# A change to a kernel

A Trainium2 kernel in raw Bass. Each change is traced through the code before it is run; then its result is given, and at the end why.

## The inputs

From the reference program:

~~~python
D_MODEL = 1024
BATCH = 1
SEQ = 512
DEPTH = 2
N_MIXERS = 2
HEAD_DIM = 128
N_MAIN_HEADS = 12
N_MEM_HEADS = 4
N_MEM = 256
INNER = (N_MAIN_HEADS + N_MEM_HEADS) * HEAD_DIM
MAIN_W = N_MAIN_HEADS * HEAD_DIM
MEM_W = N_MEM_HEADS * HEAD_DIM
RET_KEY_DIM = HEAD_DIM // 2
BLOCK_Q = 128
RET_CHUNK = 128
ROPE_BASE = 10000.0
EPS = 1e-6
NEG = -1e30
FOX_IN = 3 * MAIN_W + N_MAIN_HEADS + MEM_W + INNER
RET_IN = 2 * N_MAIN_HEADS * RET_KEY_DIM + MAIN_W + MEM_W + INNER
N_FOX = len(range(0, DEPTH, N_MIXERS))
N_RET = len(range(1, DEPTH, N_MIXERS))
DEPTH_2 = 1
GRID_W = 64
CTX_LEN = 256
D_HYENA = 512
D_GLA = D_MODEL - D_HYENA
GLA_HEADS = 4
GLA_DK = D_GLA // 2
GLA_DV = D_GLA
GLA_HEAD_DK = GLA_DK // GLA_HEADS
GLA_HEAD_DV = GLA_DV // GLA_HEADS
GATE_RANK = 16
GATE_NORMALIZER = 16.0
GLA_CHUNK = 64
SHORT_CONV = 3
FILTER_EMB = 33
FILTER_BANDS = (FILTER_EMB - 1) // 2
FILTER_HIDDEN = 64
FAST_DECAY_PCT = 0.3
SLOW_DECAY_PCT = 1.5
DECAY_TARGET = 1e-2
D_FF = 4 * D_MODEL
def setup_inputs(seed=0):
    out = dict(first_inputs(seed))
    for name, value in second_inputs(seed + 1).items():
        if name != "x":
            out[name + "_2"] = value
    return out
def setup_inputs(seed=0):
    import zlib
    import numpy as np
    out = dict(_drawn_inputs(seed))
    spreads = {}
    factors = {'mem_norm_g': 8.0,
     'ctx_2': 3.322,
     'c_ctx_2': 4.573,
     'conv_b_2': 4.389,
     'gk_w_fwd_2': 3.048,
     'gk_b_fwd_2': 8.0,
     'gk_w_bwd_2': 4.036,
     'gk_b_bwd_2': 8.0,
     'gla_norm_2': 8.0,
     'norm_mlp_2': 3.795}
    for name, (base, spread) in spreads.items():
        noise = np.random.default_rng([zlib.crc32(name.encode()), seed]).standard_normal(out[name].shape)
        drawn = base * np.exp(spread * noise) if base else spread * noise
        out[name] = __import__('jax').numpy.asarray(drawn.astype(out[name].dtype))
    for name, factor in factors.items():
        out[name] = (out[name] * factor).astype(out[name].dtype)
    return out
~~~

## The kernel

This version passes the check below. Parts that the changes do not touch are left out, as marked.

~~~python
import math
from contextlib import ExitStack
import numpy as np
import concourse.bass as bass
from concourse import mybir
ALU = mybir.AluOpType
ACT = mybir.ActivationFunctionType
AX = mybir.AxisListType
F32 = mybir.dt.float32
F32R = mybir.dt.float32r
BF16 = mybir.dt.bfloat16
U32 = mybir.dt.uint32
KB = 1024
BASE = 16640
NRAW, NW = 5, 3
# ... lines 16 to 36 left out
def weight_plan():
# ... lines 38 to 87 left out
    for n, kh in OUT2:
        pair("out2", 4 * kh, 4 * kh + 4, (256 * n,))
    for step in FF:
        if step[0] == "up":
            pair("up", 0, 8, (256 * step[1],), "s" if step[1] >= SEVEN else "w")
        else:
            pair("down", 4 * step[1], 4 * step[1] + 4, (256 * step[2],))
    return plan
PLAN = weight_plan()
# ... lines 97 to 103 stand in the diff
    def __init__(self):
        self.at, self.complete = {}, False
    def __call__(self, *name):
        return self.at[name] if self.complete else self.at.get(name)
class Signal:
    def __init__(self, marks, sem, by=1):
# ... lines 110 to 115 left out
    def also(self, *name):
        self.marks.at[name] = self, self.n
    def last(self):
        return self, self.n
# ... lines 120 to 122 left out
    def wait_ge(self, *marks):
        for m in marks:
            if m and self.seen.get(m[0], 0) < m[1]:
                self.seen[m[0]] = m[1]
                self.eng.wait_ge(m[0].sem, m[1])
class Tally:
    def wait_ge(self, *a):
        pass
    def then_inc(self, *a):
        pass
# ... lines 133 to 185 left out
def build(nc, a, out, stack):
    done = Marks()
# ... lines 188 to 192 left out
    def at(name, shape, kb, dt=F32, extra=0):
        return nc.alloc_sbuf_tensor_at(name, shape, dt, offset=BASE + int(kb * KB) + extra)
    by_pe, by_dve, by_act, by_pool = (signal(n) for n in ("tensor_done", "vector_done", "scalar_done", "gpsimd_done"))
# ... lines 196 to 203 left out
    psum = stack.enter_context(nc.psum_tensor("banks", [128, 8, 512], F32))
    bank = [psum[:, i, :] for i in range(8)]
# ... lines 206 to 208 left out
    X = at("X", [128, 8, T], 44)
    HH = at("HH", [128, 8, T], 60, F32R)
    HL = at("HL", [128, 8, T], 76, F32R)
# ... lines 212 to 227 left out
    eps, mod, modc = small["eps"], small["mod"], small["modc"]
    one = eps[:, 1:2]
# ... lines 230 to 255 left out
    sums = nc.dram_tensor("sums_dram", (12, T), F32, kind="Internal").ap()
# ... lines 257 to 300 left out
    FIRST_UP = [i for i, w in enumerate(PLAN) if w[1] == "up"][0]
    E = [at("E%d" % j, [128, T], C0 + 34 + 2 * j) for j in range(2)]
    WS = at("WS", [128, 2, 1024], 156)
    SH_, SL_ = at("SH", [128, NS, 1024], C0, F32R), at("SL", [128, NS, 1024], C0 + 12, F32R)
    XW, XS = at("XW", [128, 8, T], 140), [at("XS%d" % n, [128, 2, 2, 256], C0 + 26 + 8 * n) for n in range(2)]
    XSH, XSL = at("XSH", [128, 2, 4, 2, 256], 124, F32R), at("XSL", [128, 2, 4, 2, 256], 140, F32R)
    PS = at("PS", [128, 4, 256], C0 + 26)
# ... lines 308 to 319 stand in the diff
        return raw[:, i % NRAW, :].rearrange("p (k n) -> p k n", k=8)[:, :, 0:32]
    OFF = {0: 0, 1: T, 3: 896, 2: 1024}
    BK = {0: 2, 1: 3, 3: 3, 2: 4}
    OFF_L = {0: 0, 1: T, 2: 896}
    BK_Q = {3: 2, 2: 3, 0: 3, 1: 4}
    OFF_Q = {3: 0, 2: 0, 0: 384, 1: 0}
    OFF_S = {3: 0, 2: T, 0: 896, 1: 1024}
# ... lines 327 to 332 stand in the diff
    turns = {}
    def temp(*name):
        return (T1, T2)[turns[name] % 2]
    def temp_free(*name):
        return done("temp", turns[name] - 2) if turns[name] > 2 else None
    def tensor(pe):
        free = {i: () for i in range(8)}
        def mm(dst, w, x, start, stop):
            return pe.eng.matmul(dst, w, x, start=start, stop=stop, skip_group_check=True)
        def turn(dst, x):
            return pe.eng.transpose(dst, x, ident[:, :])
        def fold(acc, g, n, h):
            b = 6 + h
            pe.wait_ge(done("ada", g, n), *free[b])
            for j in range(4):
                i = turn(bank[b][:, 128 * j:128 * j + 128], ada_acc[acc][:, 512 * h + 128 * j:512 * h + 128 * j + 128])
            i.then_inc(*by_pe("ada turned", g, n, h))
            free[b] = (done("ada summed", g, n, h),)
# ... lines 351 to 354 left out
        def features(tag, xh, xl, kts, first, last, banks, u, hi=nothing, lo=nothing, by_k=False, hooks=None, kh=0, keep=False):
            w = halves_of(u, 4)
            if by_k:
                for k in range(4):
                    kk = kts[k]
                    for nt in range(2):
                        b, c = banks[nt], slice(128 * nt, 128 * nt + 128)
                        s0 = first and k == 0
                        pe.wait_ge(done("high", u), hi(kk), *(free[b] if s0 else ()))
                        mm(bank[b], w[0][:, k, c], xh[:, kk, :], s0, False)
                        pe.wait_ge(done("low", u))
                        mm(bank[b], w[1][:, k, c], xh[:, kk, :], False, False)
                    for nt in range(2):
                        b, c = banks[nt], slice(128 * nt, 128 * nt + 128)
                        pe.wait_ge(lo(kk))
                        i = mm(bank[b], w[0][:, k, c], xl[:, kk, :], False, last and k == 3)
                        if k == 3:
                            i.then_inc(*by_pe("half", tag, kh, nt))
                            by_pe.also("unit", tag, nt)
            for nt in range(0 if by_k else 2):
                b, c = banks[nt], slice(128 * nt, 128 * nt + 128)
                for k in range(4):
                    kk = kts[k]
                    s0 = first and k == 0
                    pe.wait_ge(done("high", u), hi(kk), *(free[b] if s0 else ()))
                    mm(bank[b], w[0][:, k, c], xh[:, kk, :], s0, False)
                    pe.wait_ge(lo(kk))
                    mm(bank[b], w[0][:, k, c], xl[:, kk, :], False, False)
                if hooks:
                    hooks.pop(0)()
                pe.wait_ge(done("low", u))
                for k in range(4):
                    i = mm(bank[b], w[1][:, k, c], xh[:, kts[k], :], False, last and k == 3)
                i.then_inc(*by_pe("half", tag, kh, nt))
                by_pe.also("unit", tag, nt)
                if nt == 1 and not keep:
                    by_pe.also("w free", u)
                if hooks:
                    hooks.pop(0)()
            if by_k and not keep:
                by_pe.also("w free", u)
            if last:
                for nt in range(2):
                    free[banks[nt]] = (done("kept", tag, nt),)
        def tokens(tag, xh, xl, n, kh, banks, u, lo=nothing, keep=False):
            w = halves_of(u, 4)
            for t in range(n):
                b = banks[t // 2]
                o = bank[b][:, 256 * (t % 2):256 * (t % 2) + 256]
                for k in range(4):
# ... lines 405 to 407 left out
                    pe.wait_ge(done("high", u), done("low", u), lo(kk), *(free[b] if s0 else ()))
# ... lines 409 to 428 left out
        def slot_128(tag, u, xh, xl, n, b, hi=nothing, lo=nothing):
            w = halves_of(u, 8)
            for k in range(8):
                pe.wait_ge(done("high", u), hi(k), *free[b])
# ... lines 433 to 435 left out
                pe.wait_ge(done("low", u))
# ... lines 437 to 439 left out
        def slot_gates(tag, u, xh, xl, n, b, hi=nothing, lo=nothing):
            w = halves_of(u, 8)[0]
            pe.wait_ge(done("high", u), done("low", u))
# ... lines 443 to 458 left out
        def mem_keys(l, j, b, beside=None):
            for kh in range(2):
                u = feed.take()
                w = halves_of(u, 4)
                for nt in range(2):
                    o, c = bank[b][:, 256 * nt:256 * nt + 256], slice(128 * nt, 128 * nt + 128)
                    for k in range(4):
                        kk = 4 * kh + k
                        s0 = kh == 0 and k == 0
                        pe.wait_ge(done("high", u), done("h", "mem", kk), *(free[b] if s0 else ()))
# ... lines 469 to 471 left out
                    pe.wait_ge(done("low", u))
# ... lines 473 to 537 left out
        pe.wait_ge(done("gates summed"), *free[6])
# ... lines 539 to 541 left out
        free[6] = (done("cq"),)
        def fox_scores(h):
            j = h % 2
            pe.wait_ge(done("q high", h // 2, j), done("k low", h // 2, j))
# ... lines 546 to 704 left out
        free[6] = (done("sum kept", "x2"),)
        pe.wait_ge(done("squared", "x2 gf"), *free[7])
        mm(bank[7], ones[:, :], ACC2[:, :], True, True).then_inc(*by_pe("sum", "x2 gf"))
        free[7] = (done("sum kept", "x2 gf"),)
# ... lines 709 to 717 left out
        free[4] = (done("even sum kept"),)
# ... lines 719 to 740 left out
        free[4] = (done("sum kept", "ctx"),)
# ... lines 742 to 895 left out
        def first_shift():
            pe.wait_ge(done("shift sums"), *free[7])
# ... lines 898 to 901 left out
        def out2(n, kh, hooks=None):
# ... lines 903 to 912 left out
        for n, kh in OUT2[3:]:
            out2(n, kh, [nothing, first_shift, nothing, nothing] if (n, kh) == (3, 1) else None)
        def first_scale():
# ... lines 916 to 918 left out
            mm(bank[6], ones[:, :], temp("last", "x3")[:, :], False, True).then_inc(*by_pe("sum", "x3"))
            by_pe.also("temp", turns["last", "x3"])
            free[6] = (done("sum kept", "x3"),)
        unit_f(("up", 0), (0, 1), *hi_lo("x3"), hooks=[nothing, first_scale, nothing, nothing])
        def seven(u):
            for kh in range(2):
                w = feed.take()
                high, low = blocks(wh[:, w % NW, :]), blocks(wl[:, w % NW, :])
                sums = [s[:, S_AT[w] % NS, :].rearrange("p (s q c) -> p s q c", s=4, q=2) for s in (SH_, SL_)]
                def of_w(j, i):
                    return high[:, j, :, i, :], low[:, j, :, i, :]
                def of_s(n):
                    return sums[0][:, n, :, :], sums[1][:, n, :, :]
                def of_x(j, h):
                    return [x[:, 4 * kh + 2 * j:4 * kh + 2 * j + 2, 256 * h:256 * h + 256] for x in (HH, HL)]
                def of_t(n):
                    return XSH[:, kh, n, :, :], XSL[:, kh, n, :, :]
                def product(b, c, a, x):
                    o, s0 = bank[b][:, 256 * c:256 * c + 256], kh == 0 and c == 0
                    for q in range(2):
                        mm(o, a[0][:, q, :], x[0][:, q, :], s0 and q == 0, False)
                        mm(o, a[0][:, q, :], x[1][:, q, :], False, False)
                    for q in range(2):
                        i = mm(o, a[1][:, q, :], x[0][:, q, :], False, kh == 1 and q == 1)
                    return i
# ... lines 944 to 957 stand in the diff
            for b in range(2, 6):
                free[b] = tuple(done("kept", ("up", u), j) for j in range(2))
        def up(u):
            if u >= SEVEN:
                seven(u)
            else:
                unit_f(("up", u), (2, 3) if u == 1 else (0, 1), *hi_lo("x4"), by_k=2 if u == 1 else 0)
# ... lines 965 to 971 stand in the diff
            b = END_BANKS[half][t]
            pe.wait_ge(*free[b], *((done("sums read"),) if b == 6 else ()))
            for k in range(4 * half, 4 * half + 4):
                pe.wait_ge(done("weighted", k))
                i = turn(bank[b][:, 128 * (k % 4):128 * (k % 4) + 128], XG[:, k, 128 * t:128 * t + 128])
            i.then_inc(*by_pe("turned out", t, half))
        pe.wait_ge(*free[6])
        for src, mark, last in ((ACC, done("squared", "x5"), False), (temp("last", "x5"), None, True)):
# ... lines 980 to 992 left out
    def vector(dve):
        eng = dve.eng
        tt, ts = eng.tensor_tensor, eng.tensor_scalar
        now = {"q read": None, "s read": None, "pt read": None, "nmx free": None, "z read": None, "v read": None}
        ada_last, ada_free, silu = {}, {}, []
        def stt(dst, x, s, y, op0, op1):
            return eng.scalar_tensor_tensor(out=dst, in0=x, scalar=s, in1=y, op0=op0, op1=op1)
        count = [0]
        def turn(*name):
            count[0] += 1
            turns[name] = count[0]
            return temp(*name)
        def temp_used(*name):
            by_dve.also("temp", turns[name])
        def split(i, u):
            if PLAN[i][0] == "s":
                v, q = S_AT[u], u % NW
                w, c = blocks(raw[:, i % NRAW, :]), blocks(psum[:, 6:8, :].rearrange("p b c -> p (b c)"))
                s = WS[:, v % 2, :].rearrange("p (s q c) -> p s q c", s=4, q=2)
                dve.wait_ge(done("copied", u), done("sums low", S_TILES[v - 2]) if v > 1 else done("l", "f", 0, 1))
# ... lines 1013 to 1017 left out
                tt(s[:, 3, :, :], c[:, 1, :, 0, :], s[:, 2, :, :], ALU.subtract).then_inc(*by_dve("summed", i))
                dve.wait_ge(done("high", u))
                tt(wl[:, q, :], psum[:, 6:8, :].rearrange("p b c -> p (b c)"), wh[:, q, :].bitcast(F32),
                   ALU.subtract).then_inc(*by_dve("low", u))
                by_dve.also("raw free", i)
            elif u in DVE_LOW:
                q = u % NW
                dve.wait_ge(done("high", u), done("w free", u - NW) if u >= NW else None)
                tt(wl[:, q, :], raw[:, i % NRAW, :], wh[:, q, :].bitcast(F32), ALU.subtract).then_inc(*by_dve("low", u))
                by_dve.also("raw free", i)
        def ada(i, g, k):
            for n, acc in enumerate(ada_targets(g)):
# ... lines 1030 to 1033 left out
                else:
                    dve.wait_ge(done("raw", i), ada_last[acc])
                    stt(ada_acc[acc][:, :], x, c[:, k:k + 1], ada_acc[acc][:, :], ALU.mult, ALU.add).then_inc(*by_dve())
# ... lines 1037 to 1040 left out
        def fold(acc, g, n, h):
            dst = (mod, modc)[n][:, 8 * g:8 * g + 8]
            dve.wait_ge(done("ada turned", g, n, h))
            eng.tensor_reduce(dst[:, 4 * h:4 * h + 4], bank[6 + h].rearrange("p (j q) -> p j q", j=4), AX.X,
                              ALU.add).then_inc(*by_dve("ada summed", g, n, h))
# ... lines 1046 to 1050 left out
        def add_square(tag, k, n, first=False, last=False, acc=ACC, free=None):
# ... lines 1052 to 1062 left out
        def scaled_low(tag, k, src, g, xh, xl):
            dve.wait_ge(done("h", tag, k))
            stt(xl[:, k, :], src[:, k, :], g, xh[:, k, :].bitcast(F32), ALU.mult, ALU.subtract).then_inc(*by_dve("l", tag, k))
        def store_q(tag, j, scale, rx):
            dve.wait_ge(done("unit", tag, j), done("scale", rx), now["q read"])
            stt(Qt[:, j, :], bank[j], -QSCALE, scale[:, :], ALU.mult, ALU.mult).then_inc(*by_dve("q", tag, j))
            by_dve.also("kept", tag, j)
        def gate_in(tag, j, dst, scale, rx):
# ... lines 1071 to 1074 left out
            stt(dst, t[:, :], 1.0, dst, ALU.add, ALU.mult).then_inc(*by_dve("gated", tag, j))
            temp_used("gate", tag, j)
        def gate_plain(tag, j, b, dst):
            t = turn("gate", tag, j)
            dve.wait_ge(done("tanh", tag, j), *wide)
            stt(dst, t[:, :], 1.0, bank[b], ALU.add, ALU.mult).then_inc(*by_dve("gated", tag, j))
# ... lines 1081 to 1103 left out
        def finish(l, tile, out, gate, gated, b):
            t = turn("out", l, tile)
            dve.wait_ge(out, gated)
            dve.wait_ge(temp_free("out", l, tile))
            stt(t[:, :], bank[b], 0.5, gate, ALU.mult, ALU.mult).then_inc(*by_dve("z used", l, tile))
# ... lines 1109 to 1117 left out
        def mem_keep(l, j, b):
            dve.wait_ge(done("unit", ("km", l, j), 0), done("scale", "mem"))
            tt(km[l][:, 2 * j:2 * j + 2, :], bank[b].rearrange("p (n t) -> p n t", n=2),
               RM[:, 0:1, :].to_broadcast([128, 2, 256]), ALU.mult).then_inc(*by_dve("kept", ("km", l, j), 0))
# ... lines 1122 to 1165 left out
        eng.tensor_tensor_scan(CT[:, :], ones[:, 0:1].to_broadcast([128, T]), CB[:, :], 0.0, ALU.mult,
                               ALU.add).then_inc(*by_dve("gates summed"))
# ... lines 1168 to 1419 left out
        def normed(tag, src, gain, scale, n, bias, xh, xl):
            def low(k):
# ... lines 1422 to 1481 left out
        def product(ft, banks):
            even_c, odd_c, even_s, odd_s = (bank[b] for b in banks)
            kec, koc, kes, kos = (KS[:, 4 * ft + n, :] for n in range(4))
            dve.wait_ge(*(done("spectrum kept", ft, n) for n in range(4)), done("even sum kept"), done("even sum"))
            for n, parts in ((2, ((even_c, kes, 0), (even_s, kec, 2), (odd_c, kos, 1), (odd_s, koc, 3))),
                             (3, ((even_c, kos, 0), (even_s, koc, 2), (odd_c, kes, 1), (odd_s, kec, 3))),
                             (0, ((even_c, kec, 0), (odd_c, koc, 1), (even_s, kes, 2), (odd_s, kos, 3))),
                             (1, ((even_c, koc, 0), (odd_c, kec, 1), (even_s, kos, 2), (odd_s, kes, 3)))):
                y, made, t = Y[:, 4 * ft + n, :], [], []
                for i, (b, k, from_phase) in enumerate(parts):
                    if i == 2 and n % 2 == 0:
                        dve.wait_ge(*made)
                        tt(y, y, t[0], ALU.add).then_inc(*by_dve("y half", ft, n))
                    dve.wait_ge(done("spectrum", "u", ft, from_phase))
                    if i == 0:
                        x = y
                    else:
                        tm[0] += 1
                        q = tm[0] % 4
                        x = TM[q][:, :]
                        t.append(x)
                        dve.wait_ge(tm_free.get(q))
                        tm_free[q] = done("y half", ft, n) if i == 1 else done("y made", ft, n) if i == 2 else None
                    tt(x, b, k, ALU.mult).then_inc(*by_dve("times", ft, n, i))
                    made.append(by_dve.last())
                if n == 1:
                    by_dve.also("product", ft)
                if ft == 0 and n == 0:
                    dve.wait_ge(*made[2:], done("y made", 0, 2))
                    tt(Y[0:1, 2, :], t[1][0:1, :], t[2][0:1, :], ALU.subtract).then_inc(*by_dve("y", 0, 2))
                dve.wait_ge(by_dve.last())
                tt(t[1], t[1], t[2], ALU.add).then_inc(*by_dve())
                if ft == 0 and n == 1:
                    dve.wait_ge(by_dve.last(), done("y made", 0, 3))
                    eng.tensor_copy(Y[0:1, 3, :], t[1][0:1, :]).then_inc(*by_dve("y", 0, 3))
                if ft == 0 and n < 2:
                    dve.wait_ge(by_dve.last())
                    eng.memset(t[1][0:1, :], 0.0).then_inc(*by_dve())
                by_dve.also("times summed", ft, n)
# ... lines 1521 to 1531 left out
        def hyena_out(c):
            t = turn("hyena", c)
            dve.wait_ge(done("inverse kept", c))
            stt(t[:, :], UT[:, c, :], P("hb", c), t[:, :], ALU.mult, ALU.add).then_inc(*by_dve())
# ... lines 1536 to 1560 left out
        eng.tensor_copy(kT[:, 1, :], bank[1]).then_inc(*by_dve("kept", ("gk", 0), 1))
# ... lines 1562 to 1600 left out
        def gla_norm(i, h, banks):
# ... lines 1602 to 1606 left out
            dve.wait_ge(by_dve.last(), temp_free("g out", i, h))
            stt(t[:, :], bank[4 + h], 0.5, RH[h][:, :], ALU.mult, ALU.mult).then_inc(*by_dve("g out", i, h))
# ... lines 1609 to 1627 left out
        for kh in range(2):
# ... lines 1629 to 1658 left out
        for k in range(8):
# ... lines 1660 to 1662 left out
            else:
                dve.wait_ge(by_dve.last())
                stt(WA[:, :], x, sh, WA[:, :], ALU.mult, ALU.add).then_inc(*by_dve())
        by_dve.also("shift sums")
        def out2_keep(n):
            for j in range(2):
                t, b = 2 * n + j, OUT_BANKS[n][j]
                dve.wait_ge(done("unit", ("out2", n), j), done("x2 scaled"))
                stt(X[:, t, :], bank[b], mod[:, 16 + t:17 + t], X[:, t, :], ALU.mult, ALU.add).then_inc(*by_dve("kept", ("out2", n), j))
                if t == 7:
                    turn("last", "x3")
                else:
                    add_square("x3", t, T, t == 0, t == 6, free=done("sum", "ctx"))
                scaled_low("x3", t, X, gx2[:, t:t + 1], HH, HL)
# ... lines 1677 to 1681 left out
        for n, kh in OUT2[3:]:
# ... lines 1683 to 1689 left out
        def norm_half(ks, kh):
            def low(k):
                dve.wait_ge(done("h", "x4", k))
                stt(HL[:, k, :], bank[4 + k % 2], mod[:, 24 + k:25 + k], HH[:, k, :].bitcast(F32), ALU.add,
                    ALU.subtract).then_inc(*by_dve("l", "x4", k))
            for k in ks:
                dve.wait_ge(done("scale rows", "x3"), done("l", "x4", k - 2) if k > 1 else None, *(done("half", ("up", 0), kh, j) for j in range(2)))
                stt(bank[4 + k % 2], X[:, k, :], gx2[:, k:k + 1], bank[7], ALU.mult, ALU.mult).then_inc(*by_dve("x4", k))
                if k > ks[0]:
                    low(k - 1)
            low(ks[-1])
        norm_half(range(0, 4), 0)
        for j in range(2):
            dve.wait_ge(done("unit", ("up", 0), j), done("scale", "x3"))
            tt(E[j][:, :], bank[j], R[:, :], ALU.mult).then_inc(*by_dve("kept", ("up", 0), j))
        norm_half(range(4, 8), 1)
        made = [0]
        def square(g, k, t):
            dve.wait_ge(done("relu", g, k))
            tt(t[:, :], t[:, :], t[:, :], ALU.mult).then_inc(*by_dve("f", g, k))
            made[0] += 1
# ... lines 1711 to 1716 stand in the diff
            dve.wait_ge(*(done("x whole", k) for k in range(4 * kh, 4 * kh + 4)), done("l", "f", 0, 1),
                        done("x sums", kh - 1) if kh else None)
            tt(XS[0][:, 0, :, :], b12, b11, ALU.subtract).then_inc(*by_dve())
            stt(XS[1][:, 0, :, :], b22, -1.0, b12, ALU.mult, ALU.subtract).then_inc(*by_dve())
            dve.wait_ge(by_dve.last())
            tt(XS[0][:, 1, :, :], b22, XS[0][:, 0, :, :], ALU.add).then_inc(*by_dve("x summed", kh, 0))
            dve.wait_ge(by_dve.last())
            tt(XS[1][:, 1, :, :], b21, XS[0][:, 1, :, :], ALU.subtract).then_inc(*by_dve("x summed", kh, 1))
        def x_sums_low(kh):
            for n in range(2):
                dve.wait_ge(done("x sums high", kh, n), done("x summed", kh, 1))
# ... lines 1728 to 1753 stand in the diff
                seven(u)
                return
            g = u // 2
            for j in range(2):
                k = 2 * (u % 2) + j
                t = turn("hidden", g, k)
                square(g, k, t)
                if made[0] % 3 == 0:
                    temp_used("hidden", g, k)
# ... lines 1763 to 1772 stand in the diff
                t = 2 * n + j
                dve.wait_ge(done("unit", ("down", g, n), j), done("kept", ("down", g - 1, n), j) if g else None)
# ... lines 1775 to 1791 stand in the diff
        eng.reciprocal(col[:, 4:8], col[:, 0:4]).then_inc(*by_dve("root inverse"))
        dve.wait_ge(by_dve.last())
        for half in range(2):
            for t in (1, 3):
                dve.wait_ge(done("turned out", t, half))
                ts(XT[:, t, 512 * half:512 * half + 512], bank[END_BANKS[half][t]], col[:, 4 + t:5 + t], None,
                   ALU.mult).then_inc(*by_dve("final", t, half))
    def scalar(act):
        eng = act.eng
        now = {"s read": None, "sm free": None, "pt read": None, "v read": None, "sq free": None}
        def fn(dst, src, f, **k):
            return eng.activation(dst, src, f, **k)
        def copy(dst, src):
            return eng.activation(dst, src, ACT.Copy)
        def split(i, u):
            act.wait_ge(done("raw", i), done("w free", u - NW) if u >= NW else None)
            if PLAN[i][0] == "g":
                copy(gate_columns(u)[:, :, 0:32], gate_rows(i)).then_inc(*by_act("high", u))
                return
            if PLAN[i][0] == "s":
                v = S_AT[u]
                act.wait_ge(done("low", S_TILES[v - 1]) if v else done("l", "x4", 7))
                copy(psum[:, 6:8, :].rearrange("p b c -> p (b c)"), raw[:, i % NRAW, :]).then_inc(*by_act("copied", u))
            copy(wh[:, u % NW, :], raw[:, i % NRAW, :]).then_inc(*by_act("high", u))
            if PLAN[i][0] == "s":
                act.wait_ge(done("summed", i), done("w free", S_TILES[v - NS]) if v >= NS else None)
                copy(SH_[:, v % NS, :], WS[:, v % 2, :]).then_inc(*by_act("sums high", u))
# ... lines 1819 to 1822 left out
        def square(tag, k, src, n, *marks, scale=1.0):
            q = temp("square", tag, k)
            act.wait_ge(*marks, temp_free("square", tag, k))
            fn(q[:, 0:n], src, ACT.Square, scale=scale).then_inc(*by_act("square", tag, k))
        def last_square(tag, src, mark):
            q = temp("last", tag)
            act.wait_ge(mark, temp_free("last", tag))
            fn(q[:, :], src, ACT.Square).then_inc(*by_act("last square", tag))
        def scales(tag, n, dst, c, free=None):
# ... lines 1832 to 1847 left out
        def tanh_kept(tag, j, dst):
            t = temp("gate", tag, j)
            act.wait_ge(done("kept", tag, j), temp_free("gate", tag, j))
            fn(t[:, :], dst, ACT.Tanh, scale=0.5).then_inc(*by_act("tanh", tag, j))
        def tanh_bank(tag, j, b):
            t = temp("gate", tag, j)
            act.wait_ge(done("unit", tag, j), temp_free("gate", tag, j))
# ... lines 1855 to 1947 left out
        for p in range(6):
            feed.unit()
            for j in range(2):
                act.wait_ge(done("kept", ("fk", p), j))
                copy(KH[:, j, :], Kt[:, j, :]).then_inc(*by_act("k high", p, j))
# ... lines 1953 to 1957 left out
            for j in range(2):
                act.wait_ge(done("kept", ("fq", p), j))
                copy(QH[:, j, :], Qt[:, j, :]).then_inc(*by_act("q high", p, j))
# ... lines 1961 to 1966 left out
            for t in range(4):
                act.wait_ge(done("unit", ("fv", p), t // 2), done("scale col", "x0"), now["v read"])
                fn((VH if t < 3 else Vt)[:, t, :], bank[t // 2][:, 256 * (t % 2):256 * (t % 2) + 256], ACT.Copy,
                   scale=rcol[:, 2 + t:3 + t]).then_inc(*by_act("v high", p, t))
# ... lines 1971 to 2088 left out
        fn(R2[:, :], temp("second scale")[:, :], ACT.Ln, scale=1.0 / 1024, bias=eps[:, 0:1]).then_inc(*by_act())
# ... lines 2090 to 2129 left out
        def hyena_out(c):
            t = temp("hyena", c)
            act.wait_ge(done("inverse", c), done("filter scale"), temp_free("hyena", c))
# ... lines 2133 to 2146 left out
        def both_gates(d):
            tiles = [temp("decay", d, n) for n in range(2)] + [T3]
            for n, b in enumerate((2, 3, 7)):
                act.wait_ge(done("gate", d, n), temp_free("decay", d, n) if n < 2 else done("lg", 0, 2) if d else None)
# ... lines 2151 to 2169 left out
        def gla_ends(i, d):
            turn = EM_TURN["ends", i, d]
            free = {(1, 0): done("unit", ("og", 1), 1), (1, 1): done("ki", 0, 1)}.get((i, d))
            act.wait_ge(done("ends", i, d), free)
            fn(EM[turn][:, :], bank[6 + d], ACT.Exp, scale=0.0625).then_inc(*by_act("ends kept", i, d))
# ... lines 2175 to 2185 left out
        def gla_square(i, h):
            k, t = 4 + 2 * i + h, temp("g square", i, h)
            act.wait_ge(done("across", 1) if i else done("within", 0, 1, h), temp_free("g square", i, h))
# ... lines 2189 to 2236 left out
        def out2_keep(n):
            for j in range(2):
                t, m = 2 * n + j, done("kept", ("out2", n), j)
                if t == 7:
                    last_square("x3", X[:, t, :], m)
                else:
                    square("x3", t, X[:, t, :], T, m)
                scaled_high("x3", t, X, gx2[:, t:t + 1], HH, m)
        for n, kh in OUT2[3:]:
# ... lines 2246 to 2255 left out
        def norm_high(ks):
            for k in ks:
                act.wait_ge(done("x4", k))
                fn(HH[:, k, :], bank[4 + k % 2], ACT.Identity, bias=mod[:, 24 + k:25 + k]).then_inc(*by_act("h", "x4", k))
        norm_high(range(0, 4))
        for j in range(2):
            act.wait_ge(done("kept", ("up", 0), j), done("shift kept"))
            fn(E[j][:, :], E[j][:, :], ACT.Relu, bias=SH[:, j:j + 1]).then_inc(*by_act("relu", 0, j))
        norm_high(range(4, 8))
        def high(g, k, t):
            act.wait_ge(done("f", g, k), done("unit", ("down", g - 2, 3), 1) if g > 1 else done("unit", ("out2", 3), 1))
            copy(FHI[g % 2][:, k, :], t[:, :]).then_inc(*by_act("h", "f", g, k))
        def x_sums_high(kh):
            for n in range(2):
                act.wait_ge(done("x summed", kh, n))
                copy(XSH[:, kh, 2 * n:2 * n + 2, :, :], XS[n][:, :, :, :]).then_inc(*by_act("x sums high", kh, n))
        def up(u):
            feed.unit()
            g = u // 2
# ... lines 2275 to 2280 stand in the diff
            for j in range(2):
                k = 2 * (u % 2) + j
                t = temp("hidden", g, k)
                act.wait_ge(done("unit", ("up", u), j), temp_free("hidden", g, k))
                fn(t[:, :], bank[j + 2 * (u == 1)], ACT.Relu).then_inc(*by_act("relu", g, k))
                by_act.also("kept", ("up", u), j)
                high(g, k, t)
# ... lines 2288 to 2295 stand in the diff
            feed.take()
            for j in range(2):
                t, m = 2 * n + j, done("kept", ("down", g, n), j)
                if g == 7 and t == 7:
                    q = temp("last", "x5")
                    act.wait_ge(temp_free("last", "x5"))
                    for h in range(2):
                        c = slice(256 * h, 256 * h + 256)
                        act.wait_ge(done("last tile", h))
                        fn(q[:, c], X[:, t, c], ACT.Square).then_inc(*by_act("last square half", h))
                elif g == 7:
                    square("x5", t, X[:, t, :], T, m)
# ... lines 2308 to 2315 stand in the diff
        fn(col[:, 0:4], bank[6][:, 0:4], ACT.Sqrt, scale=1.0 / 1024, bias=eps[:, 0:1]).then_inc(*by_act("root"))
        by_act.also("sums read")
        act.wait_ge(done("root inverse"))
        for half in range(2):
            for t in (0, 2):
                act.wait_ge(done("turned out", t, half))
                fn(XT[:, t, 512 * half:512 * half + 512], bank[END_BANKS[half][t]], ACT.Copy,
                   scale=col[:, 4 + t:5 + t]).then_inc(*by_act("final", t, half))
    def gpsimd(pool):
        tt = pool.eng.tensor_tensor
        def split(i, u):
            if u not in DVE_LOW and u not in S_AT:
                q = u % NW
                pool.wait_ge(done("high", u))
                if PLAN[i][0] == "g":
                    w = gate_columns(u)
                    tt(w[:, :, 32:64], gate_rows(i), w[:, :, 0:32].bitcast(F32), ALU.subtract).then_inc(*by_pool("low", u))
                    by_pool.also("raw free", i)
                    return
                tt(wl[:, q, :], raw[:, i % NRAW, :], wh[:, q, :].bitcast(F32), ALU.subtract).then_inc(*by_pool("low", u))
                by_pool.also("raw free", i)
            if PLAN[i][0] == "s":
                v = S_AT[u]
                pool.wait_ge(done("sums high", u))
                tt(SL_[:, v % NS, :], WS[:, v % 2, :], SH_[:, v % NS, :].bitcast(F32), ALU.subtract).then_inc(*by_pool("sums low", u))
        feed = Feed(split)
        def finish(l, tile):
            if not low_by_dve(l, tile):
                t = temp("out", l, tile)
                pool.wait_ge(done("h", "o", l, tile), done("z used", l, tile))
                tt(OL[:, tile, :], t[:, :], OH[:, tile, :].bitcast(F32), ALU.subtract).then_inc(*by_pool("l", "o", l, tile))
                by_pool.also("temp", turns["out", l, tile])
# ... lines 2348 to 2354 left out
        for k in range(8):
            q = temp("square", "mem", k)
            pool.wait_ge(done("mem in", k // 4), temp_free("square", "mem", k))
            tt(q[:, 0:256], MX[:, k, :], MX[:, k, :], ALU.mult).then_inc(*by_pool("square", "mem", k))
# ... lines 2359 to 2364 left out
        def mask_sums(h):
            pool.wait_ge(done("cb", h), done("masks"), done("f shifted", h - 1, 1) if h else done("sums kept"))
            tt(CM[:, :].rearrange("p (i m) -> p i m", i=4), CB[:, :].rearrange("p (i m) -> p i m", i=4),
               mask[:, :].rearrange("p (i m) -> p i m", i=1).to_broadcast([128, 4, 128]), ALU.add).then_inc(*by_pool("masked", h))
        mask_sums(0)
        for p in range(6):
            units(1)
            for j in range(2):
                pool.wait_ge(done("k high", p, j), done("kept", ("fk", p), j))
                tt(KL[:, j, :], Kt[:, j, :], KH[:, j, :].bitcast(F32), ALU.subtract).then_inc(*by_pool("k low", p, j))
            units(1)
            for j in range(2):
                pool.wait_ge(done("q high", p, j), done("kept", ("fq", p), j))
                tt(QL[:, j, :], Qt[:, j, :], QH[:, j, :].bitcast(F32), ALU.subtract).then_inc(*by_pool("q low", p, j))
# ... lines 2379 to 2407 left out
        def product(ft):
            for n, op in ((2, ALU.add), (3, ALU.add), (0, ALU.subtract), (1, ALU.subtract)):
                y, a, b = Y[:, 4 * ft + n, :], TM[(tm[0] + 1) % 4][:, :], TM[(tm[0] + 2) % 4][:, :]
                tm[0] += 3
                if n % 2:
                    pool.wait_ge(done("times", ft, n, 1))
                    tt(y, y, a, ALU.add).then_inc(*by_pool("y half", ft, n))
                pool.wait_ge(done("times summed", ft, n), done("y half", ft, n))
                tt(y, y, b, op).then_inc(*by_pool("y made", ft, n))
                if ft or n < 2:
                    by_pool.also("y", ft, n)
        product(0)
        units(1)
        feed.split_next()
        product(1)
        units(2)
        for c in (1, 2):
            t = temp("hyena", c)
            pool.wait_ge(done("h", "y", c), done("hyena", c))
            tt(YL[:, c, :], t[:, :], YH[:, c, :].bitcast(F32), ALU.subtract).then_inc(*by_pool("l", "y", c))
            by_pool.also("temp", turns["hyena", c])
        feed.take()
        units(2)
        def gla_scale(i):
            for d in range(2):
                x = EM[EM_TURN["decays", i, d]]
                pool.wait_ge(done("em", i, d), done("kept", ("gk", 0), i))
                tt(KI[i][d][:, :], kT[:, i, :], x[:, :], ALU.mult).then_inc(*by_pool("ki", i, d))
        def zero_scores(i, mark):
            pool.wait_ge(mark)
            for d in range(2):
                for h in range(2):
                    pool.eng.memset(AT[i][d][h][:, :], 0.0).then_inc(*by_pool("zeroed", i))
# ... lines 2441 to 2448 left out
            feed.take()
        units(1)
        made = [0]
        def low(g, k, t):
            made[0] += 1
            if made[0] % 3 or g >= SEVEN // 2:
# ... lines 2455 to 2463 stand in the diff
            for k in (1, 0) if u >= SEVEN else (0, 1):
                k += 2 * (u % 2)
                if low(g, k, temp("hidden", g, k)):
                    by_pool.also("temp", turns["hidden", g, k])
# ... lines 2468 to 2476 stand in the diff
            else:
                feed.take()
    def sync(sp):
        dma = sp.eng.dma_start
        def load(i):
            if i < len(PLAN):
# ... lines 2483 to 2491 left out
        for i in range(4):
            dma(X[:, 2 * i:2 * i + 2, :], a["xT"][:, 2 * i:2 * i + 2, :]).then_inc(*x_in[i]("x in", i))
# ... lines 2494 to 2505 left out
        sp.wait_ge(done("sums"))
        dma(sums, CT[0:12, :]).then_inc(*stored("sums kept"))
        def load_c(h):
            if h < 12:
                sp.wait_ge(done("sums kept"), done("f shifted", h - 1, 1) if h else done("gates summed"),
                           done("masked", h - 1) if h else None)
                dma(CB[:, :], sums[h:h + 1, :].to_broadcast([128, T])).then_inc(*cb_in("cb", h))
# ... lines 2513 to 2521 left out
        for i in range(2):
            dma(X[:, 2 * i:2 * i + 2, :], a["xT"][:, 2 * i:2 * i + 2, :]).then_inc(*x_in[i]("x again", i))
        for n in range(16):
            feed.take()
            if n == 1:
                sp.wait_ge(done("f out", 11))
                for i in (2, 3):
                    dma(X[:, 2 * i:2 * i + 2, :], a["xT"][:, 2 * i:2 * i + 2, :]).then_inc(*x_in[i]("x again", i))
# ... lines 2530 to 2595 left out
    done.complete = True
# ... lines 2597 to 2718 left out
~~~

## The check

Each version is built for the chip and then run in the instruction-level simulator with its race detector on. The run must end, and the outputs must be finite and agree with the reference within bounds. A version can fail by a data race, a semaphore race, a deadlock, NaN or inf, wrong values, a read of memory that it has not written, or a refusal by the build. The simulator fills memory that was never written with NaN and refuses most reads of bytes that still belong to an earlier tile.

## Change 1, to the kernel above

~~~diff
--- before.py
+++ after.py
@@ -97,7 +97,7 @@
 S_TILES = [u for u, w in enumerate(w for w in PLAN if w[0] != "ada") if w[0] == "s"]
 S_AT = {u: v for v, u in enumerate(S_TILES)}
 NS = 3
-DVE_LOW = frozenset([*range(73), 164])
+DVE_LOW = frozenset([*range(73), 164, *range(186, 194)])
 def ada_targets(g):
     return [(0, 2, 0, 2, 2, 2)[g]] + ([(1, 3)[g]] if g < 2 else [])
 class Marks:
@@ -308,12 +308,14 @@
     FHI = [at("FHI%d" % g, [128, 4, T], 92 + 16 * g, F32R) for g in range(2)]
     FLO = [at("FLO%d" % g, [128, 4, T], 100 + 16 * g, F32R) for g in range(2)]
     XG, XT = at("XG", [128, 8, T], 60), at("XT", [128, 4, 1024], 92)
-    END_BANKS = ((2, 3, 4, 5), (7, 0, 1, 6))
+    END_BANKS = ((0, 1, 4, 5), (7, 2, 3, 6))
     def P(name, i=0, n=1):
         o = PAR[name][0] + i
         return par[:, o:o + n]
     def blocks(tile):
         return tile.rearrange("p (j q i c) -> p j q i c", j=2, q=2, i=2)
+    def of_seven(j):
+        return psum[:, 4:6, 0:256] if j else psum[:, 2:4, 0:256]
     def gate_columns(u):
         return wh[:, u % NW, :].rearrange("p (k n) -> p k n", k=8)
     def gate_rows(i):
@@ -327,6 +329,7 @@
     PLACE = {0: (2, 0, 5, 0), 1: (3, 0, 4, 0), 3: (3, 384, 4, 384), 2: (6, 0, 2, 0)}
     OUT_BANKS = ((0, 1), (6, 7), (2, 3), (4, 5))
     HY_BANKS = ((6, 7, 2, 3), (4, 5, 6, 7))
+    DOWN_BANKS = ((0, 1), (2, 3))
     SP_BANKS = ((2, 3, 4, 5), (6, 7, 0, 1))
     EM_TURN = {("ends", 0, 0): 1, ("ends", 0, 1): 0, ("decays", 0, 0): 1, ("decays", 0, 1): 0,
                ("decays", 1, 0): 1, ("decays", 1, 1): 2, ("ends", 1, 0): 3, ("ends", 1, 1): 0}
@@ -944,14 +947,14 @@
                 pe.wait_ge(done("high", w), done("low", w), done("x sums", kh), *free[2])
                 product(2, 0, of_w(1, 0), of_x(1, 0))
                 product(2, 1, of_w(0, 0), of_x(0, 0)).then_inc(*by_pe("seven", u, kh, 0))
-                pe.wait_ge(done("sums high", w), done("sums low", w), *free[3])
-                product(3, 0, of_w(1, 1), of_t(3))
-                product(3, 1, of_s(2), of_t(1)).then_inc(*by_pe("seven", u, kh, 1))
-                pe.wait_ge(*free[4])
-                product(4, 0, of_s(1), of_t(0))
-                product(4, 1, of_s(0), of_t(2)).then_inc(*by_pe("seven", u, kh, 2))
+                pe.wait_ge(done("sums high", w), done("sums low", w), *free[4])
+                product(4, 0, of_w(1, 1), of_t(3))
+                product(4, 1, of_s(2), of_t(1)).then_inc(*by_pe("seven", u, kh, 1))
                 pe.wait_ge(*free[5])
-                product(5, 0, of_s(3), of_x(1, 1)).then_inc(*by_pe("seven", u, kh, 3))
+                product(5, 0, of_s(1), of_t(0))
+                product(5, 1, of_s(0), of_t(2)).then_inc(*by_pe("seven", u, kh, 2))
+                pe.wait_ge(*free[3])
+                product(3, 0, of_s(3), of_x(1, 1)).then_inc(*by_pe("seven", u, kh, 3))
                 by_pe.also("w free", w)
             for b in (6, 7):
                 free[b] = (done("low", w),)
@@ -965,7 +968,7 @@
         def down(g, n):
             u = feed.take()
             pe.wait_ge(*(done("l", "f", g, k) for k in range(4)))
-            features(("down", g, n), FHI[g % 2], FLO[g % 2], range(4), True, True, (0, 1), u)
+            features(("down", g, n), FHI[g % 2], FLO[g % 2], range(4), True, True, DOWN_BANKS[n % 2], u)
         for step in FF[1:]:
             (up if step[0] == "up" else down)(*step[1:])
         def turn_out(t, half):
@@ -1711,6 +1714,10 @@
             if made[0] % 3 == 0:
                 dve.wait_ge(done("h", "f", g, k))
                 tt(FLO[g % 2][:, k, :], t[:, :], FHI[g % 2][:, k, :].bitcast(F32), ALU.subtract).then_inc(*by_dve("l", "f", g, k))
+        def x_whole(kh):
+            for k in range(4 * kh, 4 * kh + 4):
+                dve.wait_ge(done("h", "x4", k), done("l", "x4", k))
+                tt(XW[:, k, :], HH[:, k, :].bitcast(F32), HL[:, k, :].bitcast(F32), ALU.add).then_inc(*by_dve("x whole", k))
         def x_sums(kh):
             x = XW[:, 4 * kh:4 * kh + 4, :].rearrange("p (j q) (h c) -> p j q h c", q=2, c=256)
             b11, b12, b21, b22 = (x[:, j, :, h, :] for j in range(2) for h in range(2))
@@ -1728,26 +1735,22 @@
                 tt(XSL[:, kh, 2 * n:2 * n + 2, :, :], XS[n][:, :, :, :], XSH[:, kh, 2 * n:2 * n + 2, :, :].bitcast(F32),
                    ALU.subtract).then_inc(*by_dve("x sums", kh))
         def seven(u):
-            g, n = u // 2, 2 * (u % 2)
             kept = done("kept", ("up", u - 1), 0) if u > SEVEN else None
             dve.wait_ge(done("seven", u, 1, 1), done("first product", u), kept)
-            tt(PS[:, 1, :], bank[3][:, 256:512], PS[:, 0, :], ALU.add).then_inc(*by_dve())
+            tt(PS[:, 1, :], bank[4][:, 256:512], PS[:, 0, :], ALU.add).then_inc(*by_dve())
             dve.wait_ge(done("seven", u, 1, 2), by_dve.last())
-            tt(PS[:, 2:4, :], psum[:, 4, :].rearrange("p (a c) -> p a c", a=2), PS[:, 1:2, :].to_broadcast([128, 2, 256]),
+            tt(PS[:, 2:4, :], psum[:, 5, :].rearrange("p (a c) -> p a c", a=2), PS[:, 1:2, :].to_broadcast([128, 2, 256]),
                ALU.add).then_inc(*by_dve())
-            t = turn("hidden", g, n + 1)
-            dve.wait_ge(by_dve.last(), temp_free("hidden", g, n + 1))
-            tt(t[:, :].rearrange("p (a c) -> p a c", a=2), psum[:, 3:5, 0:256], PS[:, 3:4, :].to_broadcast([128, 2, 256]),
-               ALU.add).then_inc(*by_dve("kept", ("up", u), 1))
-            hidden(g, n + 1, t)
-            t = turn("hidden", g, n)
-            dve.wait_ge(done("seven", u, 1, 3), temp_free("hidden", g, n))
-            tt(t[:, :].rearrange("p (a c) -> p a c", a=2), psum[:, 2:6:3, 0:256], PS[:, 0:3:2, :],
-               ALU.add).then_inc(*by_dve("kept", ("up", u), 0))
-            hidden(g, n, t)
-        def hidden(g, k, t):
             dve.wait_ge(by_dve.last())
-            stt(t[:, :], t[:, :], 0.0, t[:, :], ALU.max, ALU.mult).then_inc(*by_dve("f", g, k))
+            tt(of_seven(1), of_seven(1), PS[:, 3:4, :].to_broadcast([128, 2, 256]), ALU.add).then_inc(*by_dve("seven summed", u, 1))
+            dve.wait_ge(done("seven", u, 1, 3))
+            tt(of_seven(0), of_seven(0), PS[:, 0:3:2, :], ALU.add).then_inc(*by_dve("seven summed", u, 0))
+            for j in (1, 0):
+                k = 2 * (u % 2) + j
+                t = turn("hidden", u // 2, k)[:, :].rearrange("p (a c) -> p a c", a=2)
+                dve.wait_ge(done("relu", u // 2, k))
+                stt(t, of_seven(j), 0.0, t, ALU.max, ALU.mult).then_inc(*by_dve("f", u // 2, k))
+                by_dve.also("kept", ("up", u), j)
         def up(u):
             feed.unit()
             if u >= SEVEN:
@@ -1763,10 +1766,9 @@
             if u == 1:
                 for j in range(2):
                     square(g, j, E[j])
-            if u == 2:
-                x_sums(0)
-            if u == 3:
-                x_sums_low(1)
+                x_whole(0)
+            if u > 1:
+                x_sums(u - 2)
         def down(g, n):
             feed.take()
             for j in range(2):
@@ -1775,17 +1777,17 @@
                 if g == 7 and t == 7:
                     for h in range(2):
                         c = slice(256 * h, 256 * h + 256)
-                        stt(X[:, t, c], bank[j][:, c], mod[:, 40 + t:41 + t], X[:, t, c], ALU.mult, ALU.add).then_inc(*by_dve("last tile", h))
+                        stt(X[:, t, c], bank[DOWN_BANKS[n % 2][j]][:, c], mod[:, 40 + t:41 + t], X[:, t, c], ALU.mult, ALU.add).then_inc(*by_dve("last tile", h))
                     by_dve.also("kept", ("down", g, n), j)
                     turn("last", "x5")
                     continue
-                stt(X[:, t, :], bank[j], mod[:, 40 + t:41 + t], X[:, t, :], ALU.mult, ALU.add).then_inc(*by_dve("kept", ("down", g, n), j))
+                stt(X[:, t, :], bank[DOWN_BANKS[n % 2][j]], mod[:, 40 + t:41 + t], X[:, t, :], ALU.mult, ALU.add).then_inc(*by_dve("kept", ("down", g, n), j))
                 if g == 7:
                     add_square("x5", t, T, t == 0, t == 6, free=done("sum", "x3"))
-            if (g, n) == (0, 0):
-                x_sums_low(0)
+            if g == 0 and n in (0, 2):
+                x_sums_low(n // 2)
             if (g, n) == (0, 1):
-                x_sums(1)
+                x_whole(1)
         for step in FF[1:]:
             (up if step[0] == "up" else down)(*step[1:])
         dve.wait_ge(done("root"))
@@ -2275,6 +2277,10 @@
             if u >= SEVEN:
                 act.wait_ge(done("seven", u, 1, 0), done("kept", ("up", u - 1), 0) if u > SEVEN else done("x sums", 1))
                 copy(PS[:, 0, :], bank[2][:, 256:512]).then_inc(*by_act("first product", u))
+                for j in (1, 0):
+                    k = 2 * (u % 2) + j
+                    act.wait_ge(done("seven summed", u, j), temp_free("hidden", g, k))
+                    fn(temp("hidden", g, k)[:, :].rearrange("p (a c) -> p a c", a=2), of_seven(j), ACT.Relu).then_inc(*by_act("relu", g, k))
                 for k in (2 * (u % 2) + 1, 2 * (u % 2)):
                     high(g, k, temp("hidden", g, k))
                 return
@@ -2288,8 +2294,8 @@
             if u == 1:
                 for j in range(2):
                     high(g, j, E[j])
-            if u == 2:
-                x_sums_high(0)
+            if u > 1:
+                x_sums_high(u - 2)
         def down(g, n):
             if (g, n) == (7, 0):
                 fn(sm[:, 0:1], one, ACT.Sqrt).then_inc(*by_act())
@@ -2308,8 +2314,6 @@
                 if g == 7:
                     act.wait_ge(m, done("seven", 15, 1, 3))
                     fn(XG[:, t, :], X[:, t, :], ACT.Copy, scale=P("gfin", t)).then_inc(*by_act("weighted", t))
-            if (g, n) == (0, 1):
-                x_sums_high(1)
         for step in FF[1:]:
             (up if step[0] == "up" else down)(*step[1:])
         act.wait_ge(done("sum col", "x5"))
@@ -2455,9 +2459,6 @@
                 pool.wait_ge(done("h", "f", g, k), done("f", g, k))
                 tt(FLO[g % 2][:, k, :], t[:, :], FHI[g % 2][:, k, :].bitcast(F32), ALU.subtract).then_inc(*by_pool("l", "f", g, k))
                 return True
-        def x_whole(k):
-            pool.wait_ge(done("h", "x4", k), done("l", "x4", k))
-            tt(XW[:, k, :], HH[:, k, :].bitcast(F32), HL[:, k, :].bitcast(F32), ALU.add).then_inc(*by_pool("x whole", k))
         def up(u):
             feed.unit()
             g = u // 2
@@ -2468,9 +2469,6 @@
             if u == 1:
                 for j in range(2):
                     low(g, j, E[j])
-            if u in (1, 2):
-                for k in range(4 * u - 4, 4 * u):
-                    x_whole(k)
         for step in FF[1:]:
             if step[0] == "up":
                 up(step[1])
~~~

### Trace

1. The hunks in order:
- `DVE_LOW` gains tiles 186 to 193: the low halves in `wl` move from gpsimd to vector.
- `END_BANKS` becomes ((0,1,4,5),(7,2,3,6)). New `of_seven(j)` views columns 0:256 of banks 4,5 (j=1) or 2,3 (j=0).
- `DOWN_BANKS` alternates (0,1) and (2,3).
- Tensor `seven`: old bank 3 becomes 4, old 4 becomes 5, old 5 becomes 3. `down` takes the new banks.
- Vector: `x_whole` arrives from gpsimd; `seven` sums in PSUM in place and then multiplies; `hidden` goes; `x_sums` and `x_sums_low` move; `down` reads the new banks.
- Scalar: two Relu calls per seven unit; `x_sums_high(1)` moves to up 3.
- Gpsimd: `x_whole` removed.

2. Tiles 186 to 193. Could two engines write one `wl` slot, or neither? Gpsimd tests `u not in DVE_LOW and u not in S_AT`. Vector tests for "s" first and then `elif u in DVE_LOW`. Each tile has exactly one writer, and "low" and "raw free" are both marked by it. The vector branch waits `done("high", u)` and `done("w free", u - NW)`. The scalar copy that makes "high" already needs that same "w free", so vector gains no dependency on tensor that "high" lacks. Closed.

3. Product mapping in `seven`. Formerly j=1 read `psum[:, 3:5, 0:256]`, holding of_w(1,1)·of_t(3) and of_s(1)·of_t(0). These are now in (4,0) and (5,0), which is `of_seven(1)`. Formerly j=0 read banks 2 and 5, holding of_w(1,0)·of_x(1,0) and of_s(3)·of_x(1,1). These are now in (2,0) and (3,0). `PS[:, 1]` adds bank 4 columns 256:512, of_s(2)·of_t(1), formerly (3,1). `PS[:, 2:4]` adds both halves of bank 5, formerly bank 4. Each bank's first matmul still starts with `s0 = kh == 0 and c == 0`; the Trainium skill's PSUM page says that start clears the whole bank's bits, so one start per bank suits banks 2, 4, 5 and 3. Engine writes do not change the bits, so the in-place sums cannot spoil the next unit's start. Values are unchanged.

4. Collisions during unit u, kh=1:
- "seven" 0 finishes bank 2; scalar copies its columns 256:512 while tensor writes 4.
- "seven" 1 finishes 4; vector reads it after `done("first product", u)` while tensor writes 5 or 3.
- "seven" 2 finishes 5; vector reads it, then waits `by_dve.last()` for `PS[:, 3]` and updates banks 4,5 in place, while of banks 2 to 5 tensor can only be on 3.
- `done("seven", u, 1, 3)` precedes the sum on banks 2,3.
- Scalar's Relu for j=1 reads 4,5 after "seven summed" 1, while vector may be on 2,3.
- Vector's `stt` for j=1 waits "relu" and reads 4,5 while scalar may be on 2,3.
No two engines share a bank. Each vector instruction takes one PSUM input, with SBUF as the other, and writes 4-byte data, which is legal.

5. Reuse by tensor. After seven, `free[2..5]` holds both "kept" marks of the unit. Each is now made by `by_dve.also("kept", ("up", u), j)` after the `stt`, which has waited for Relu, so both readers are finished. A down with n odd takes banks 2,3, waits for both marks through `features`, and leaves `free[2]`, `free[3]` as that down's "kept". The next `seven` waits `*free[2]` before bank 2 and `*free[3]` before bank 3. For the first odd down, `free[2]` and `free[3]` come from up 1, whose "kept" is made after scalar's Relu of banks 2,3. Vector's reads use the matching `bank[DOWN_BANKS[n % 2][j]]` in both the last-tile and ordinary forms. Closed.

6. Can the new vector wait on scalar deadlock? Scalar issues first product, Relu 1, Relu 0, high 1, high 0. Vector issues both sums before waiting for any Relu. Relu needs "temp" turn minus 2, made by gpsimd's `low` of unit u-1 (for u=4, by `low` or vector's `temp_used` of earlier units); those need "h" and "f" issued earlier. Take u=9, g=4: Relu waits on the u=8 lows, and high for u=8 waits only on its "f" and on down (2,3). With the evident order, in which group g-1's downs run among group g's ups, that down is long past when tensor reaches the odd down waiting for "kept" of 9. The same holds for u=15, the last. No cycle appears.

7. Temporaries and values. `turn` is still called for j=1 and then j=0, so the two tiles alternate as before. Scalar writes after `temp_free`, vector multiplies in place after "relu", and scalar's `high` and gpsimd's `low` wait for "f". max(x,0)·relu(x) is the former square. The next `PS[:, 0]` write waits "kept" of u-1, j=0, which follows every use of PS in that unit. Closed.

8. The x buffers. XW is 140 to 156 KB and XSL is the same 16 KB. `XSL[:, 0]` is 140 to 148, which is XW tiles 0 to 3; `XSL[:, 1]` is 148 to 156, tiles 4 to 7. `x_sums_low(0)` waits "x summed" (0,1), so the reads of tiles 0 to 3 are over, and `x_whole(1)` then writes only tiles 4 to 7. `x_sums_low(1)` follows `x_sums(1)` in the same way. XS reuse is covered by `done("x sums", kh - 1)`, behind which lies scalar's "x sums high". XS[1] overlaps E, and `done("l", "f", 0, 1)` covers the later E tile; E0's low is done by vector itself (third square), ahead of the "x whole" marks that `x_sums` waits for. Could vector write XW before an older user of those bytes is finished? `norm_half` waited for both halves of up 0, after tensor's older reads, and "h" of x4 stands behind scalar; gpsimd's older outputs fed tensor. No open user shows.

9. Order of the moved sums. The FF list is left out. The former vector code made `x_sums(1)` at down (0,1) and its low at up 3, so down (0,1) precedes up 3. New order: `x_whole(0)` at up 1, `x_sums(0)` at up 2, low 0 at down (0,0), `x_whole(1)` at down (0,1), `x_sums(1)` at up 3, low 1 at down (0,2). If down (0,2) preceded up 3, vector would wait on scalar's copy, which would wait on a later vector sum: a deadlock. A list alternating one up with two downs puts up 3 between them; the printed lines fit this without proving it. Up 4 on tensor waits `done("x sums", kh)`.

10. The tail. The last downs (7,2) and (7,3) use 0,1 and 2,3. The end transposes use eight distinct banks, each with its `free`, and bank 6 also waits "sums read". Readers index `END_BANKS`. XG overwrites HH only after `done("seven", 15, 1, 3)`, still the last product of a unit. Closed.

11. No fault is found. The riskiest new access is the in-place sum and double read of banks 2 to 5. It is closed by "seven summed", "relu" and the "kept" mark after `stt`. The one remaining doubt is the unprinted place of up 3 relative to down (0,2). The forecast is a pass.

Verdict before the run: it passes the check (chance of passing: 85 in 100).

### Result

The version passed the check.

## Why change 1 passed

A near version was refused by the build:

~~~text
AssertionError: scalar_tensor_tensor: in0 and in1 cannot both be in PSUM; an instruction reads at most one non-scalar input from PSUM (copy one to SBUF first)
  line 1759, in up: seven(u)
  line 1745, in seven: hidden(u, 1, o)
  line 1754, in hidden: stt(t[:, :].rearrange("p (a c) -> p a c", a=2), o, 0.0, o, ALU.max, ALU.mult).then_inc(*by_dve("f", g, k))
  line 1000, in stt: return eng.scalar_tensor_tensor(out=dst, in0=x, scalar=s, in1=y, op0=op0, op1=op1)
~~~

From that version to this one (the hunks that bear on the fault; one other is left out):

~~~diff
--- before.py
+++ after.py
@@ -315,4 +315,6 @@
     def blocks(tile):
         return tile.rearrange("p (j q i c) -> p j q i c", j=2, q=2, i=2)
+    def of_seven(j):
+        return psum[:, 4:6, 0:256] if j else psum[:, 2:4, 0:256]
     def gate_columns(u):
         return wh[:, u % NW, :].rearrange("p (k n) -> p k n", k=8)
@@ -1736,22 +1738,18 @@
             kept = done("kept", ("up", u - 1), 0) if u > SEVEN else None
             dve.wait_ge(done("seven", u, 1, 1), done("first product", u), kept)
-            tt(PS[:, 1, :], bank[3][:, 256:512], PS[:, 0, :], ALU.add).then_inc(*by_dve())
+            tt(PS[:, 1, :], bank[4][:, 256:512], PS[:, 0, :], ALU.add).then_inc(*by_dve())
             dve.wait_ge(done("seven", u, 1, 2), by_dve.last())
-            tt(PS[:, 2:4, :], psum[:, 4, :].rearrange("p (a c) -> p a c", a=2), PS[:, 1:2, :].to_broadcast([128, 2, 256]),
+            tt(PS[:, 2:4, :], psum[:, 5, :].rearrange("p (a c) -> p a c", a=2), PS[:, 1:2, :].to_broadcast([128, 2, 256]),
                ALU.add).then_inc(*by_dve())
-            o = psum[:, 3:5, 0:256]
             dve.wait_ge(by_dve.last())
-            tt(o, o, PS[:, 3:4, :].to_broadcast([128, 2, 256]), ALU.add).then_inc(*by_dve())
-            hidden(u, 1, o)
-            o = psum[:, 2:6:3, 0:256]
+            tt(of_seven(1), of_seven(1), PS[:, 3:4, :].to_broadcast([128, 2, 256]), ALU.add).then_inc(*by_dve("seven summed", u, 1))
             dve.wait_ge(done("seven", u, 1, 3))
-            tt(o, o, PS[:, 0:3:2, :], ALU.add).then_inc(*by_dve())
-            hidden(u, 0, o)
-        def hidden(u, j, o):
-            g, k = u // 2, 2 * (u % 2) + j
-            t = turn("hidden", g, k)
-            dve.wait_ge(by_dve.last(), temp_free("hidden", g, k))
-            stt(t[:, :].rearrange("p (a c) -> p a c", a=2), o, 0.0, o, ALU.max, ALU.mult).then_inc(*by_dve("f", g, k))
-            by_dve.also("kept", ("up", u), j)
+            tt(of_seven(0), of_seven(0), PS[:, 0:3:2, :], ALU.add).then_inc(*by_dve("seven summed", u, 0))
+            for j in (1, 0):
+                k = 2 * (u % 2) + j
+                t = turn("hidden", u // 2, k)[:, :].rearrange("p (a c) -> p a c", a=2)
+                dve.wait_ge(done("relu", u // 2, k))
+                stt(t, of_seven(j), 0.0, t, ALU.max, ALU.mult).then_inc(*by_dve("f", u // 2, k))
+                by_dve.also("kept", ("up", u), j)
         def up(u):
             feed.unit()
@@ -2280,4 +2278,8 @@
                 act.wait_ge(done("seven", u, 1, 0), done("kept", ("up", u - 1), 0) if u > SEVEN else done("x sums", 1))
                 copy(PS[:, 0, :], bank[2][:, 256:512]).then_inc(*by_act("first product", u))
+                for j in (1, 0):
+                    k = 2 * (u % 2) + j
+                    act.wait_ge(done("seven summed", u, j), temp_free("hidden", g, k))
+                    fn(temp("hidden", g, k)[:, :].rearrange("p (a c) -> p a c", a=2), of_seven(j), ACT.Relu).then_inc(*by_act("relu", g, k))
                 for k in (2 * (u % 2) + 1, 2 * (u % 2)):
                     high(g, k, temp("hidden", g, k))
~~~

The place most easily broken is the new square of each seven unit, because its sums now stay in PSUM. `of_seven(j)` is a PSUM view, and squaring max(x, 0) needs x twice. The near version passed one PSUM view, `o`, as both tensor inputs, `stt(t..., o, 0.0, o, ALU.max, ALU.mult)`, and the build refused it: "in0 and in1 cannot both be in PSUM". The PSUM page of the Trainium skill states the rule as well: a VectorE instruction may take at most one tensor input from PSUM, and given two the chip reads the second as zeros without an error.

In this version scalar first writes the Relu of `of_seven(j)` into the SBUF tile `temp("hidden", g, k)`. Vector waits `done("relu", u // 2, k)` and runs `stt(t, of_seven(j), 0.0, t, ALU.max, ALU.mult)`, with one input in PSUM and one in SBUF. "seven summed" orders the Relu after the in-place sum. "kept" comes after the `stt`, so tensor starts the banks again only when both readers are finished.

The trace in hindsight. Step 4 decided it: "one PSUM input, with SBUF as the other" is the rule the near version broke. Steps 5 and 7 close the reuse of banks and temporaries. Steps 6 and 9 leaned on the order of the list `FF`, which is left out, and step 8 on unprinted older users of XW's bytes; the pass settles these doubts for the simulator.

To carry over. When a change leaves a vector operand in PSUM instead of SBUF, count the tensor inputs from PSUM in every instruction that reads it (apart from the `MATCH_VALUE_LOAD` pairs that the PSUM page exempts): two, even of the same view, are refused. Then check that the SBUF copy is ordered after the sum and before the bank is released.
